# A change to a kernel

A Trainium2 kernel in raw Bass. Each change is traced through the code before it is run; then its result is given, and at the end why.

## The inputs

From the reference program:

~~~python
D_MODEL = 1024
BATCH = 1
SEQ = 1024
DEPTH = 1
GRID_W = 64
CTX_LEN = 256
D_MIX = D_MODEL
D_MLSTM = D_MIX // 2
D_CONV = D_MIX - D_MLSTM
M_HEADS = 4
V_DIM = D_MLSTM // M_HEADS
QK_DIM = V_DIM // 2
D_QK = M_HEADS * QK_DIM
N_GATES = 4 * M_HEADS
CHUNK = 128
CONV_WIDTH = 31
N_EXPERTS = 64
TOP_K = 8
D_EXPERT = D_MODEL // 4
D_SHARED = D_EXPERT
ROUTE_SCALE = 2.5
EXPERT_BLOCK = 128
EPS = 1e-6
IN_SPLITS = (D_QK, 2 * D_QK, 2 * D_QK + D_MLSTM, 2 * D_QK + 2 * D_MLSTM,
             2 * D_QK + 2 * D_MLSTM + N_GATES, 2 * D_QK + 2 * D_MLSTM + N_GATES + D_CONV)
D_IN = 2 * D_QK + 2 * D_MLSTM + N_GATES + 2 * D_CONV
CHUNK_2 = 64
LEFT_CHUNKS = 8
BAND = LEFT_CHUNKS + 1
ATTN_HEADS = 8
HEAD_DIM = 64
D_ATTN = ATTN_HEADS * HEAD_DIM
MAX_REL = 256
REL_FUTURE = CHUNK_2 - 1
N_REL = REL_FUTURE + MAX_REL + 1
D_SSM = D_MODEL // 2
SSM_GROUP = 16
SSM_GROUPS = D_SSM // SSM_GROUP
SSM_STATE = 64
STEP_MIN = 0.001
STEP_MAX = 0.1
N_BRANCH = 2
N_GROUPS = 4
TOP_K_2 = 2
def setup_inputs(seed=0):
    out = dict(first_inputs(seed))
    for name, value in second_inputs(seed + 1).items():
        if name != "x":
            out[name + "_2"] = value
    return out
def setup_inputs(seed=0):
    import zlib
    import numpy as np
    out = dict(_drawn_inputs(seed))
    spreads = {}
    factors = {'conv_ln_b': 2.819,
     'mix_norm_gain_2': 3.657,
     'b_gate_2': 8.0,
     'q_gain_2': 8.0,
     'k_gain_2': 5.985,
     'rel_bias_2': 5.44,
     'ssm_lambda_re_2': 64.0,
     'ssm_log_step_2': 18.887,
     'ssm_b_re_2': 31.728,
     'ssm_b_im_2': 24.624,
     'ssm_c_re_2': 28.848,
     'ssm_c_im_2': 24.952,
     'b_glu_2': 23.275,
     'group_bias_2': 46.705,
     'expert_bias_2': 33.413,
     'ssm_lambda_im_2': 6.289,
     'ffn_norm_gain_2': 4.721}
    for name, (base, spread) in spreads.items():
        noise = np.random.default_rng([zlib.crc32(name.encode()), seed]).standard_normal(out[name].shape)
        drawn = base * np.exp(spread * noise) if base else spread * noise
        out[name] = jnp.asarray(drawn.astype(out[name].dtype))
    for name, factor in factors.items():
        out[name] = (out[name] * factor).astype(out[name].dtype)
    return out
~~~

## The kernel

This version passes the check below. Parts that the changes do not touch are left out, as marked.

~~~python
import math
from contextlib import ExitStack
import concourse.bass as bass
from concourse import mybir
F32 = mybir.dt.float32
F32R = mybir.dt.float32r
I32 = mybir.dt.int32
ACT = mybir.ActivationFunctionType
ALU = mybir.AluOpType
AX_X = mybir.AxisListType.X
P = 128
D = 1024
KD = D // P
# ... lines 14 to 43 left out
    def link(self, eng, ins):
        self.then(ins)
        self.wait(eng)
# ... lines 47 to 51 left out
    sb = lambda name, shape, dt=F32: nc.alloc_sbuf_tensor(name, shape, dt)
    s.psum = nc.alloc_psum_tensor("psum", [P, 8 * 512], F32)
    s.bank = [s.psum[:, i * 512:(i + 1) * 512] for i in range(8)]
    s.ident = sb("ident", [P, P])
# ... lines 56 to 72 left out
    s.act_c = Chain(nc, "act_own")
# ... lines 74 to 90 left out
def stage_condition(s):
    nc, A = s.nc, s.A
    with nc.sbuf_tensor("v1", [P, P], F32) as v1, nc.sbuf_tensor("v2", [18, P], F32) as v2, \
            nc.sbuf_tensor("v3", [TAPS * KC, P], F32) as v3, \
            nc.sbuf_tensor("wada", [P, 2, KD, D], F32) as wada, \
            nc.sbuf_tensor("c_part", [P, 2, D], F32) as part:
# ... lines 97 to 200 left out
class LaterSections:
    TILES, KH = 8, KD // 2
    def __init__(self, s, at, slots, part, gain_row):
        self.s, self.at, self.slots, self.part, self.gain_row = s, at, slots, part, gain_row
# ... lines 205 to 226 left out
    def multiply(self, dve, q):
        s, c = self.s, self.s.dve_c
        j, kh = divmod(q, 2)
        dve.wait_ge(self.ada_in[q % 2], 16 * (q // 2 + 1))
        if kh == 0 and j >= 2:
            dve.wait_ge(self.tile_done, self.at[j - 2] + 1)
        to = self.part[:, j % 2, :]
        for k in range(self.KH):
            w, scale = self.slots[q % 2][:, k, :], s.cond[:, kh * self.KH + k, 0:1]
            if kh == 0 and k == 0:
                c.link(dve, dve.tensor_scalar(to, w, scale, None, ALU.mult))
            else:
                c.link(dve, dve.scalar_tensor_tensor(to, w, scale, to, ALU.mult, ALU.add))
        dve.sem_inc(self.ada_used, 1)
# ... lines 241 to 265 left out
def stage_norm(s, name, src, n_tiles, dst, gain, shift, loaded=None, rows_to=None, sums=None, keep=None):
    nc = s.nc
    G = min(4, n_tiles)
    with nc.sbuf_tensor(f"{name}_sq", [P, 2, D], F32) as sq, \
            nc.sbuf_tensor(f"{name}_xn", [P, n_tiles, D], F32) as xn, \
            nc.sbuf_tensor(f"{name}_ss", [P, n_tiles], F32) as ss, \
            nc.sbuf_tensor(f"{name}_rs", [P, n_tiles], F32) as rs:
        summed, inverted, rooted = sem(s, f"{name}_summed"), sem(s, f"{name}_inverted"), sem(s, f"{name}_rooted")
        normed, turned, moved_a, moved_v = (sem(s, f"{name}_{x}") for x in ("normed", "turned", "moved_a", "moved_v"))
# ... lines 275 to 334 left out
def stage_norm_rows(s, name, dst, gain, shift, rows_to, keep):
    nc = s.nc
    G = 4
    with nc.sbuf_tensor(f"{name}_xn", [P, NT, D], F32) as xn, nc.sbuf_tensor(f"{name}_gain", [P, D], F32) as gain_row, \
            nc.sbuf_tensor(f"{name}_shift", [P, D], F32) as shift_row, \
            nc.sbuf_tensor(f"{name}_ss", [P, NT], F32) as ss, nc.sbuf_tensor(f"{name}_rs", [P, NT], F32) as rs:
        inverted, rooted, spread = sem(s, f"{name}_inverted"), sem(s, f"{name}_rooted"), sem(s, f"{name}_spread")
        scaled, normed_v, normed_p = (sem(s, f"{name}_{x}") for x in ("scaled", "normed_v", "normed_p"))
        turned, moved_a, moved_v, kept, src_kept, shift_set = (sem(s, f"{name}_{x}") for x in ("turned", "moved_a", "moved_v", "kept", "src_kept", "shift_set"))
# ... lines 344 to 351 left out
        with nc.Block() as block:
# ... lines 353 to 362 left out
            def _(act):
                act.wait_ge(inverted, 1)
                act.activation(rs[:, :], ss[:, :], ACT.Sqrt).then_inc(rooted, 1)
                if shift:
                    act.wait_ge(spread, 2)
                    act.activation(whole(shift_row[:, :]), split(s.psum[:, 1024:2048]), ACT.Copy).then_inc(shift_set, 1)
                for i in range(1, KD * NT // G, 2):
                    g, k = divmod(i, KD)
                    act.wait_ge(turned, i + 1)
                    act.activation(dst[:, k, g * G * P:(g + 1) * G * P], s.bank[i % 8][:, 0:G * P], ACT.Copy).then_inc(moved_a, 1)
# ... lines 373 to 381 left out
            def _(dve):
# ... lines 383 to 399 left out
                for i in range(0, KD * NT // G, 2):
                    g, k = divmod(i, KD)
                    dve.wait_ge(turned, i + 1)
                    dve.tensor_copy(dst[:, k, g * G * P:(g + 1) * G * P], s.bank[i % 8][:, 0:G * P]).then_inc(moved_v, 1)
            @block.tensor
            def _(pe):
# ... lines 406 to 410 left out
                for i in range(KD * NT // G):
# ... lines 412 to 420 left out
                    last.then_inc(turned, 1)
# ... lines 422 to 427 left out
    for j, before in reversed(list(enumerate((8, 10, 12, 14, 16, 18, 42, 45)))):
        plan.insert(before, ("ada", j, 0))
    return plan
def stage_project(s):
# ... lines 432 to 441 left out
    with nc.sbuf_tensor("w_ring", [P, 2, KD, 512], F32) as ring:
# ... lines 443 to 449 left out
        with nc.Block() as block, nc.sbuf_tensor("b_gt", [P, 2, N_GT], F32) as b_gt, \
                nc.sbuf_tensor("w_gt", [P, KD, N_GT], F32) as w_gt, \
                nc.sbuf_tensor("ada_slot", [P, KD // 2, 512], F32) as slot, nc.sbuf_tensor("ada_part", [P, 2, 512], F32) as part, \
# ... lines 453 to 513 left out
            def _(dve):
# ... lines 515 to 518 left out
                for i, (kind, a, n) in enumerate(plan):
# ... lines 520 to 534 left out
                    elif kind == "v":
                        moved = dve.tensor_tensor(s.v_aug[:, a, :, 0:DV], bank[:, :].rearrange("p (h v) -> p h v", h=H1),
                                                  b_v.rearrange("p (h v) -> p h v", h=H1), ALU.add)
                    elif kind == "gt":
                        moved = dve.tensor_tensor(s.gates[:, a, :], bank[:, 0:N_GT], b_gt[:, 0, :], ALU.add)
# ... lines 540 to 545 left out
                    else:
# ... lines 547 to 551 left out
                        moved = dve.scalar_tensor_tensor(to, bank[:, :].rearrange("p (r w) -> p r w", w=GRID), bias,
# ... lines 553 to 557 left out
            def _(act):
                n_sig = 0
                for i, (kind, a, n) in enumerate(plan):
# ... lines 561 to 567 left out
                    if kind == "kt":
                        act.activation(s.k_tok[:, a, :], bank[:, 0:2 * P], ACT.Copy).then_inc(moved_a, 1)
# ... lines 570 to 587 left out
def stage_gates(s):
    nc = s.nc
    V = {n: nc.sbuf_tensor(f"g_{n}", [P, STEPS, 2, H1], F32) for n in ("LI", "FG", "AB", "MN", "BT", "TOT", "CM", "MT", "tmp", "tmp2")}
    with ExitStack() as ctx:
# ... lines 592 to 598 left out
        with nc.Block() as block:
            @block.vector
            def _(dve):
# ... lines 602 to 613 left out
                dve.tensor_tensor(flat(V["FG"]), flat(V["MN"]), flat(V["AB"]), ALU.subtract).then_inc(lf_ready, 1)
# ... lines 615 to 620 left out
                dve.tensor_tensor(flat(s.E), flat(V["LI"]), flat(V["BT"]), ALU.subtract).then_inc(e_ready, 1)
# ... lines 622 to 656 left out
            def _(pe):
# ... lines 658 to 663 left out
                pe.transpose(s.bank[3][0:NCOL, 0:P], flat(s.E), s.ident[:, :]).then_inc(e_turned, 1)
                pe.wait_ge(scans_ready, 2)
                pe.transpose(s.bank[4][:, 0:NCOL], ET[:, 1, :], s.ident[0:NCOL, 0:NCOL])
                pe.transpose(s.bank[4][:, P:P + NCOL], ET[:, 2, :], s.ident[0:NCOL, 0:NCOL]).then_inc(scans_turned, 1)
                pe.wait_ge(mt_ready, 1)
                pe.transpose(s.bank[5][0:NCOL, 0:P], flat(V["tmp"]), s.ident[:, :]).then_inc(mt_turned, 1)
            @block.gpsimd
            def _(pool):
                pool.wait_ge(e_ready, 1)
                pool.partition_all_reduce(flat(s.EM), flat(s.E), P, bass.bass_isa.ReduceOp.max).then_inc(e_max, 1)
# ... lines 674 to 676 left out
    sb = lambda name, shape: s.mixer.enter_context(nc.sbuf_tensor(name, shape, F32))
# ... lines 678 to 694 left out
    s.E, s.EM, s.MX, s.EI, s.EN, s.WS, s.EA = (sb(n, [P, STEPS, 2, H1]) for n in ("E", "EM", "MX", "EI", "EN", "WS", "EA"))
# ... lines 696 to 865 left out
def stage_mix(s):
    nc, A = s.nc, s.A
    N = 512
    with nc.sbuf_tensor("sqh", [P, NT, D_V], F32) as sqh, nc.sbuf_tensor("norm_g", [P, D_V], F32) as norm_g, \
# ... lines 870 to 872 left out
        h_ready, turned, moved_v, moved_a = (sem(s, f"x_{x}") for x in ("h_ready", "turned", "moved_v", "moved_a"))
        mean_done, centred, squared, var_done, y_inv, y_root, y_ready = (sem(s, f"x_{x}") for x in ("mean_done", "centred", "squared", "var_done", "y_inv", "y_root", "y_ready"))
        with nc.Block() as block:
# ... lines 876 to 885 left out
            def _(pe):
# ... lines 887 to 897 left out
                for i in range(2 * H1):
# ... lines 899 to 905 left out
                    last.then_inc(turned, 1)
            @block.vector
            def _(dve):
# ... lines 909 to 935 left out
                for i in range(0, 2 * H1, 2):
                    g, k = divmod(i, H1)
                    dve.wait_ge(turned, i + 1)
                    dve.tensor_copy(s.hT[:, k, g * N:(g + 1) * N], s.bank[4 + i % 4][:, :]).then_inc(moved_v, 1)
            @block.scalar
            def _(act):
# ... lines 942 to 949 left out
                for i in range(1, 2 * H1, 2):
                    g, k = divmod(i, H1)
                    act.wait_ge(turned, i + 1)
                    act.activation(s.hT[:, k, g * N:(g + 1) * N], s.bank[4 + i % 4][:, :], ACT.Copy).then_inc(moved_a, 1)
# ... lines 954 to 959 left out
class Post:
    def __init__(self, s, name, y, post, stack, loaded=None, x_back=None):
# ... lines 962 to 964 left out
        self.ss = stack.enter_context(s.nc.sbuf_tensor(f"{name}_pss", [P, NT], F32))
# ... lines 966 to 968 left out
    def scalar(self, act, t):
        one = self.ss[:, t:t + 1]
        act.activation(self.sq[:, 0, :], self.y[:, t % self.slots, :], ACT.Square, accum_out=one).then_inc(self.summed, 1)
        act.wait_ge(self.inverted, t + 1)
        act.activation(one, one, ACT.Sqrt).then_inc(self.rooted, 1)
# ... lines 974 to 986 left out
    def vector(self, dve, t):
        one = self.ss[:, t:t + 1]
        dve.wait_ge(self.summed, t + 1)
        self.s.dve_c.link(dve, dve.tensor_scalar(one, one, 1.0 / D, EPS, ALU.mult, ALU.add))
        dve.reciprocal(one, one).then_inc(self.inverted, 1)
        dve.wait_ge(self.rooted, t + 1)
        y = self.y[:, t % self.slots, :]
        dve.scalar_tensor_tensor(y, y, one, self.gain, ALU.mult, ALU.mult).then_inc(self.scaled, 1)
# ... lines 995 to 999 left out
def stage_out(s, name, src_T, src_low, w_src, post, x_src=None, bias_src=None, src_high=None):
    nc = s.nc
    with ExitStack() as stack:
        sb = lambda n, shape: stack.enter_context(nc.sbuf_tensor(f"{name}_{n}", shape, F32))
# ... lines 1004 to 1017 left out
        R = lambda ap: ap.bitcast(F32R)
        inline = Post(s, name, y, post, stack, (x_in, 16 * NT)) if post is not None else None
        def src_part(eng, k):
            eng.wait_ge(src_cut, k + 1)
            eng.tensor_tensor(R(src_low[:, k, :]), src_T[:, k, :], src_high[:, k, :], ALU.subtract).then_inc(src_ready[k % 2], 1)
        with nc.Block() as block:
# ... lines 1024 to 1051 left out
            def _(act):
                for k in range(KD):
                    act.activation(R(src_high[:, k, :]), src_T[:, k, :], ACT.Copy).then_inc(src_cut, 1)
                    if k % 2 == 1:
                        act.wait_ge(w_in[k // 2], 16)
                        act.activation(R(w_high[:, k - 1:k + 1, :]), w[:, k - 1:k + 1, :], ACT.Copy).then_inc(w_cut, 1)
# ... lines 1058 to 1076 left out
            def _(dve):
                for k in range(0, KD, 2):
                    src_part(dve, k)
                    dve.wait_ge(w_cut, k // 2 + 1)
                    dve.tensor_tensor(R(w_low[:, k:k + 2, :]), w[:, k:k + 2, :], w_high[:, k:k + 2, :], ALU.subtract).then_inc(w_ready, 1)
# ... lines 1082 to 1098 left out
class Moe:
    def __init__(self, s, name, E, K, F):
        self.name, self.E, self.K, self.F = name, E, K, F
        self.NB = T * K // P + E
# ... lines 1103 to 1120 left out
    def load(self, sp, e, r):
        w_gate, w_up, w_down = self.sources
        for part, src in ((self.GATE, w_gate), (self.UP, w_up)):
            sp.dma_start(self.raw[r][:, part], src[bass.ds(e, 1), :, :].rearrange("o (p k) f -> p (o k f)", p=P)).then_inc(self.w_in[r], 16)
        sp.dma_start(self.raw[r][:, self.DOWN].rearrange("p (k d) -> p k d", d=D),
                     w_down[bass.ds(e, 1), :, :].rearrange("o (k p) d -> p (o k) d", p=P)).then_inc(self.w_in[r], 16)
def stage_route1(s, mo, gate, mask, shared):
    nc, A = s.nc, s.A
    E = mo.E
    with nc.sbuf_tensor("w_router", [P, KD, E], F32) as w, nc.sbuf_tensor("b_router", [P, E], F32) as b, \
            nc.sbuf_tensor("score", [P, NT, E], F32) as score, nc.sbuf_tensor("biased", [P, NT, E], F32) as biased, \
            nc.sbuf_tensor("rest", [P, NT, E], F32) as rest, nc.sbuf_tensor("top", [P, NT, 8], F32) as top, \
            nc.sbuf_tensor("wsum", [P, NT], F32) as wsum:
        w_in, logits_done, scored = sem(s, "r_w_in"), sem(s, "r_logits_done"), sem(s, "r_scored")
        with nc.Block() as block:
            @block.sync
            def _(sp):
                sp.dma_start(w[:, :, :], A["w_router"][0].rearrange("(p k) e -> p k e", p=P)).then_inc(w_in, 16)
                sp.dma_start(b[:, :], A["b_router"][0:1, :].to_broadcast([P, E])).then_inc(w_in, 16)
                shared.load(sp)
            @block.tensor
            def _(pe):
                pe.wait_ge(w_in, 32)
                for t in range(NT):
                    for k in range(KD):
                        last = pe.matmul(s.bank[0][:, t * E:(t + 1) * E], s.hT[:, k, t * P:(t + 1) * P], w[:, k, :],
# ... lines 1147 to 1149 left out
            def _(act):
                act.wait_ge(logits_done, 1)
                act.activation(score[:, :, :], s.bank[0][:, :].rearrange("p (t e) -> p t e", e=E), ACT.Sigmoid).then_inc(scored, 1)
# ... lines 1153 to 1169 left out
def stage_dispatch(s, mo, gate, mask, start, idx_g, idx_s, row_w, side=None):
    nc = s.nc
    E, K, NB, name = mo.E, mo.K, mo.NB, mo.name
    with nc.sbuf_tensor(f"{name}_key", [P, NT, E], F32) as key, nc.sbuf_tensor(f"{name}_blocks", [P, E], F32) as blocks, \
            nc.sbuf_tensor(f"{name}_before", [P, NT + 1, E], F32) as before, nc.sbuf_tensor(f"{name}_ends", [P, E + 1], F32) as ends, \
            nc.sbuf_tensor(f"{name}_base", [P, E], F32) as base, nc.sbuf_tensor(f"{name}_keys", [P, NT, 8], F32) as keys, \
            nc.sbuf_tensor(f"{name}_dest", [P, NT, K], I32) as dest, nc.sbuf_tensor(f"{name}_pair", [P, NT, K, 3], F32) as pair, \
            nc.sbuf_tensor(f"{name}_hit", [P, E], F32) as hit, nc.sbuf_tensor(f"{name}_tok_i", [P, NT], I32) as tok_i, \
# ... lines 1178 to 1180 left out
        scattered, read_back, turned, iotas = (sem(s, f"{name}_{x}") for x in ("scattered", "read_back", "tab_turned", "iotas"))
        with nc.Block() as block:
# ... lines 1183 to 1194 left out
            def _(sp):
# ... lines 1196 to 1200 left out
                if side:
                    side.store(sp)
# ... lines 1203 to 1206 left out
            def _(pe):
                pe.matmul(s.bank[0][:, 0:NT * E], s.tri_le[:, :], mask[:, :, :].rearrange("p t e -> p (t e)"), start=True, stop=True)
                pe.matmul(s.bank[1][:, 0:NT * E], s.ones[:, :], mask[:, :, :].rearrange("p t e -> p (t e)"), start=True, stop=True).then_inc(ranks_done, 1)
                if side:
                    side.tensor(pe)
                pe.wait_ge(read_back, 16)
                for c in range(3):
                    last = pe.transpose(s.bank[2][:, c * P:c * P + NB], back[0:NB, :, c], s.ident[0:NB, 0:NB])
                last.then_inc(turned, 1)
            @block.scalar
            def _(act):
                if side:
                    side.scalar(act)
            @block.vector
            def _(dve):
# ... lines 1222 to 1234 left out
                c.link(dve, dve.tensor_copy(before[:, 1:NT + 1, :], s.bank[1][:, 0:NT * E].rearrange("p (t e) -> p t e", t=NT)))
# ... lines 1236 to 1239 left out
                c.link(dve, dve.tensor_tensor_scan(ends[:, 1:E + 1], s.ones[:, 0:E], blocks[:, :], 0.0, ALU.mult, ALU.add))
                c.then(dve.tensor_copy(start[:, :], ends[:, :]))
                c.link(dve, dve.tensor_scalar(base[:, :], ends[:, 0:E], float(P), None, ALU.mult))
                tiles = [P, NT, E]
                c.link(dve, dve.tensor_tensor(before[:, 0:NT, :], before[:, 0:NT, :], base[:, :].rearrange("p (o e) -> p o e", o=1).to_broadcast(tiles), ALU.add))
                c.link(dve, dve.tensor_tensor(key[:, :, :], s.bank[0][:, 0:NT * E].rearrange("p (t e) -> p t e", t=NT), before[:, 0:NT, :], ALU.add))
                c.link(dve, dve.tensor_tensor(key[:, :, :], key[:, :, :], mask[:, :, :], ALU.mult))
                for t in range(NT):
                    c.link(dve, dve.max(keys[:, t, :], key[:, t, :]))
                    c.then(dve.tensor_scalar(dest[:, t, :], keys[:, t, 0:K], -1.0, None, ALU.add))
                    for k in range(K):
# ... lines 1251 to 1256 stand in the diff
                c.then(dve.memset(idx_g[:, NB:NB + 2], T))
                c.then(dve.tensor_copy(idx_g[:, 0:NB], s.bank[2][:, 0:NB]))
                c.then(dve.tensor_copy(idx_s[:, 1:NB + 1], s.bank[2][:, P:P + NB]))
                c.then(dve.memset(row_w[:, 0:1], 0.0))
                c.then(dve.tensor_copy(row_w[:, 1:NB + 1], s.bank[2][:, 2 * P:2 * P + NB]))
                c.wait(dve)
def stage_experts(s, mo, start, idx_g, idx_s, row_w):
    nc = s.nc
    E, F, NB, name = mo.E, mo.F, mo.NB, mo.name
    KF = F // P
    R = lambda ap: ap.bitcast(F32R)
    with ExitStack() as stack:
        sb = lambda n, shape, dt=F32: stack.enter_context(nc.sbuf_tensor(f"{name}_{n}", shape, dt))
        for r in range(2, mo.RAW):
            mo.add_slot(s, r)
        raw, low, w_in = mo.raw, mo.low, mo.w_in
# ... lines 1273 to 1279 stand in the diff
        gu_done, silu_ready, hid_ready, hid_turned = (sem(s, f"{name}_{x}") for x in ("gu_done", "silu_ready", "hid_ready", "hid_turned"))
        hh_ready, hl_ready, down_done, y_ready, added = (sem(s, f"{name}_{x}") for x in ("hh_ready", "hl_ready", "down_done", "y_ready", "added"))
        w_high, w_low = sem(s, f"{name}_w_high"), sem(s, f"{name}_w_low")
# ... lines 1283 to 1302 stand in the diff
                for e in range(2, mo.RAW):
                    mo.load(sp, e, e)
                with sp.Fori(1, E // 4) as ep:
                    for b in range(4):
                        sp.wait_ge(down_done, first_block(sp, 4 * ep + b - 3) + HEAD)
                        mo.load(sp, 4 * ep + b, b)
            @block.gpsimd
            def _(pool):
                def gather(g):
# ... lines 1312 to 1314 left out
                    pool.indirect_dma_start(xg[:, :], None, mo.rows, bass.IndirectOffsetOnAxis(ap=ig_now[:, 0:1], axis=0),
                                            bounds_check=T - 1, oob_is_err=False).then_inc(gathered, 16)
# ... lines 1317 to 1319 left out
                    pool.wait_ge(is_set, g + 1)
                    pool.wait_ge(y_ready, g + 1)
                    pool.sem_inc(y_seen, 1)
                    pool.indirect_dma_start(mo.acc, bass.IndirectOffsetOnAxis(ap=is_now[:, 0:1], axis=0), y_blk[:, :], None,
                                            compute_op=ALU.add).then_inc(added, 16)
                def one(g):
                    scatter(g)
# ... lines 1327 to 1336 stand in the diff
                gather(0)
                pool.wait_ge(y_zero, 1)
                pool.dma_start(mo.acc[T:T + P, :], y_blk[:, :]).then_inc(added, 16)
                pool.wait_ge(turned, 2)
                pool.wait_ge(gathered, 16)
                gather(1)
                experts(pool, expert)
                end = first_block(pool, E)
                scatter(end)
                pool.wait_ge(gathered, 16 * (end + 2))
                pool.wait_ge(added, 16 * (end + 2))
            @block.tensor
# ... lines 1349 to 1435 stand in the diff
                experts(act, expert)
                weigh(first_block(act, E))
            @block.vector
            def _(dve):
                def cut(e, r):
                    for i, part in enumerate(PARTS):
                        dve.wait_ge(w_high, 3 * e + i + 1)
                        dve.tensor_tensor(R(low[r][:, part]), raw[r][:, part], high[r % mo.HIGH][:, part], ALU.subtract).then_inc(w_low, 1)
                def take(g, i):
# ... lines 1445 to 1469 stand in the diff
                take(0, 1)
# ... lines 1471 to 1476 stand in the diff
        self.ws, self.wsd = tensor("ws", [P, 2, KD, F1]), tensor("wsd", [P, self.KF, D])
        self.silu, self.hid, self.y = tensor("sh_silu", [P, 2, 512]), tensor("sh_hid", [P, self.KF, T]), tensor("sh_y", [P, self.Y, D])
        self.w_in, self.gu_done, self.silu_ready, self.hid_ready, self.down_done, self.moved = (
            sem(s, f"sh_{x}") for x in ("w_in", "gu_done", "silu_ready", "hid_ready", "down_done", "moved"))
        self.stored = [sem(s, f"sh_stored{i}") for i in range(self.Y)]
    def load(self, sp):
        A = self.s.A
        for i, n in enumerate(("ws_gate", "ws_up")):
# ... lines 1485 to 1493 left out
    def tensor(self, pe):
        s, KF = self.s, self.KF
        pe.wait_ge(self.w_in, 48)
        for i in range(2 * KF):
            n, f = divmod(i, KF)
            if i >= 2:
                pe.wait_ge(self.hid_ready, i - 1)
            for g in range(2):
# ... lines 1502 to 1504 left out
                last.then_inc(self.gu_done, 1)
        for i in range(2 * NT):
            t, n = divmod(i, 2)
            if t % 4 == 0:
                pe.wait_ge(self.hid_ready, KF * (t // 4 + 1))
            if i >= 2:
                pe.wait_ge(self.moved, i - 1)
            for f in range(KF):
                last = pe.matmul(s.bank[6 + i % 2], self.hid[:, f, t * P:(t + 1) * P], self.wsd[:, f, n * 512:(n + 1) * 512],
                                 start=(f == 0), stop=(f == KF - 1))
            last.then_inc(self.down_done, 1)
    def scalar(self, act):
        for i in range(2 * self.KF):
            act.wait_ge(self.gu_done, 2 * i + 1)
# ... lines 1519 to 1531 stand in the diff
            if t >= self.Y:
                dve.wait_ge(self.stored[t % self.Y], 16 * (t // self.Y))
            dve.tensor_copy(self.y[:, t % self.Y, n * 512:(n + 1) * 512], self.s.bank[6 + i % 2]).then_inc(self.moved, 1)
def ffn1(s):
    nc, A = s.nc, s.A
    mo = Moe(s, "moe1", E1, TOP1, F1)
    gain, shift = (lambda k: s.mod[:, 3, k, 0:1]), (lambda k: s.mod[:, 2, k, 0:1])
    x_kept = nc.dram_tensor("x1_kept", (T, D), F32, kind="Internal").ap()
    stage_norm_rows(s, "norm_f", s.hT, gain, shift, mo.rows, x_kept)
    with ExitStack() as tables:
        tab = lambda name, shape, dt: tables.enter_context(nc.sbuf_tensor(name, shape, dt))
        start = tab("start1", [P, mo.E + 1], I32)
# ... lines 1544 to 1546 left out
        with ExitStack() as routing:
            gate, mask = (routing.enter_context(nc.sbuf_tensor(n, [P, NT, mo.E], F32)) for n in ("gate1", "mask1"))
# ... lines 1549 to 1585 left out
N_REL = FUTURE + MAX_REL + 1
REXT = P - 1 + KEYS
GRP, SG, SP_ = 32, 16, 64
GG = GRP // 2
# ... lines 1590 to 1595 left out
class RelativeBias:
    LO = P - 1 - FUTURE
    def __init__(self, s, stack):
# ... lines 1599 to 1601 left out
        self.row = stack.enter_context(s.nc.sbuf_tensor("rext", [H2, REXT + 1], F32))
# ... lines 1603 to 1613 left out
    def extend(self, dve):
        row, lo, hi = self.row, self.LO, self.LO + N_REL
        dve.wait_ge(self.rel_in, 16)
        dve.tensor_copy(row[:, 0:lo], row[:, lo:lo + 1].to_broadcast([H2, lo])).then_inc(self.ext_ready, 1)
        dve.tensor_copy(row[:, hi:REXT + 1], row[:, hi - 1:hi].to_broadcast([H2, REXT + 1 - hi])).then_inc(self.ext_ready, 1)
# ... lines 1619 to 1622 left out
class SsmParameters:
# ... lines 1624 to 1626 left out
        sb = lambda name, shape: stack.enter_context(s.nc.sbuf_tensor(name, shape, F32))
# ... lines 1628 to 1644 left out
    def sub(self, dve, o, a, b):
        self.s.dve_c.link(dve, dve.tensor_tensor(o, a, b, ALU.subtract))
# ... lines 1647 to 1655 left out
    def load(self, sp):
# ... lines 1657 to 1660 left out
        for r, n in enumerate(("ssm_b_re_2", "ssm_b_im_2")):
            sp.dma_start(self.B[:, r, :, :], A[n][0].rearrange("(g two) p c -> (two p) g c", two=2)).then_inc(self.b_in, 16)
        for r, n in enumerate(("ssm_c_re_2", "ssm_c_im_2")):
# ... lines 1664 to 1667 left out
    def tensor(self, pe):
        pe.wait_ge(self.spread, 1)
        pe.wait_ge(self.ins, 48)
        for i in range(3):
            last = pe.transpose(self.s.bank[4][:, i * GG:(i + 1) * GG], self.lam[:, i, :], self.s.ident[0:GG, 0:GG])
        last.then_inc(self.lam_turned, 1)
        pe.wait_ge(self.c_in, 16 * 2 * GG)
        for i in range(4):
            last = pe.transpose(self.s.bank[5][:, i * P:(i + 1) * P], self.X[:, i, :], self.s.ident[:, :])
        last.then_inc(self.c_turned, 1)
    def exponent(self, act):
        c = self.s.act_c
# ... lines 1680 to 1709 left out
        for part in TWO_PI:
# ... lines 1711 to 1755 left out
def stage_qkv(s, qT, kT, v_tok, q_tok, k_tok, bias, ssm):
# ... lines 1757 to 1759 left out
    with nc.sbuf_tensor("w2_ring", [P, 2, KD, 512], F32) as ring, nc.sbuf_tensor("qk_ss", [P, 2, NT * H2], F32) as ss:
        w_ready = [sem(s, f"a_w{i}") for i in range(3)]
        done, copied_v, copied_a, squared, inverted, rooted = (sem(s, f"a_{x}") for x in ("done", "copied_v", "copied_a", "squared", "inverted", "rooted"))
        normed, turned, moved_v, moved_a = (sem(s, f"a_{x}") for x in ("normed", "turned", "moved_v", "moved_a"))
        sq = (qT, kT)
        flat = lambda x: x[:, :, :].rearrange("p a b -> p (a b)")
        with nc.Block() as block:
# ... lines 1767 to 1777 left out
            def _(pe):
# ... lines 1779 to 1790 left out
                for i in range(16):
# ... lines 1792 to 1798 left out
                    last.then_inc(turned, 1)
# ... lines 1800 to 1806 left out
            def _(dve):
# ... lines 1808 to 1832 left out
                for i in range(0, 16, 2):
                    g, m, n = i // 8, (i % 8) // 2, i % 2
                    dve.wait_ge(turned, i + 1)
# ... lines 1836 to 1838 left out
            def _(act):
                def copies(g):
                    for t in range(1, NT, 2):
                        act.wait_ge(done, g * NT + t + 1)
                        act.activation(toks[g][:, t, :], s.bank[(g * NT + t) % 4], ACT.Copy).then_inc(copied_a, 1)
# ... lines 1844 to 1852 left out
                act.activation(s.gain_q[:, :], s.vec2[:, 16:17], ACT.Copy, scale=HD ** -0.5).then_inc(s.gain_q_set, 1)
                act.wait_ge(s.gain_q_set, 1)
                for i in range(1, 16, 2):
                    g, m, n = i // 8, (i % 8) // 2, i % 2
                    act.wait_ge(turned, i + 1)
                    act.activation((qT, kT)[g][:, m, n * 512:(n + 1) * 512], s.bank[4 + i % 4], ACT.Copy,
                                   scale=s.gain_q[:, :] if g == 0 else s.vec2[:, 17:18]).then_inc(moved_a, 1)
def stage_attention(s, qT, kT, v_tok, bias, y_tok, yT):
# ... lines 1861 to 1863 left out
    with nc.sbuf_tensor("lg", [P, 2, KEYS], F32) as lg, nc.sbuf_tensor("pr", [P, 2, KEYS], F32) as pr, \
            nc.sbuf_tensor("prT", [P, 2, KEYS], F32) as prT, nc.sbuf_tensor("mx", [P, 2, 4], F32) as mx:
        scored, biased, maxed, exped, turned, moved, attended, taken = (sem(s, f"t_{x}") for x in ("scored", "biased", "maxed", "exped", "turned", "moved", "attended", "taken"))
# ... lines 1867 to 1870 left out
        with nc.Block() as block:
            @block.tensor
            def _(pe):
# ... lines 1874 to 1886 left out
                for u, (i, h) in enumerate(units):
# ... lines 1888 to 1893 left out
                    last.then_inc(turned, 1)
# ... lines 1895 to 1939 left out
            def _(act):
                def exp(u):
                    n, _ = span(units[u][0])
                    act.wait_ge(maxed, u + 1)
                    if u >= 2:
                        act.wait_ge(turned, u - 1)
# ... lines 1946 to 1949 left out
                for u, (i, h) in enumerate(units):
                    n, _ = span(i)
                    act.wait_ge(turned, u + 1)
                    if u >= 2:
                        act.wait_ge(attended, u - 1)
                    act.activation(prT[:, u % 2, 0:n], s.psum[:, 2048:2048 + n], ACT.Copy).then_inc(moved, 1)
# ... lines 1956 to 1961 left out
        sb = lambda name, shape: ctx.enter_context(nc.sbuf_tensor(name, shape, F32))
# ... lines 1963 to 1974 left out
def stage_ssm_tables(s, t):
    nc, A = s.nc, s.A
    V, WT, TM, EC, ES, MG, dskip = t["V"], t["WT"], t["TM"], t["EC"], t["ES"], t["MG"], t["dskip"]
    with ExitStack() as ctx:
        sb = lambda name, shape: ctx.enter_context(nc.sbuf_tensor(name, shape, F32))
# ... lines 1980 to 1989 left out
        with nc.Block() as block:
# ... lines 1991 to 2035 left out
            def _(act):
                for i in range(8):
                    act.wait_ge(k_done, i + 1)
                    act.activation(K16[:, groups_of(i), :], s.bank[i][0:SG, :].rearrange("p (g n) -> p g n", g=4), ACT.Copy).then_inc(k_moved, 1)
                for i in range(8):
                    act.wait_ge(w_turned, i + 1)
                    act.activation(WT[:, :, :].rearrange("p a n -> p (a n)")[:, i * 512:(i + 1) * 512], s.bank[i], ACT.Copy).then_inc(w_moved, 1)
            @block.vector
            def _(dve):
# ... lines 2045 to 2054 left out
                while n < NCH:
                    part = lambda i: tmp[i][:, 0:GG * n].rearrange("p (g c) -> p g c", g=GG)
# ... lines 2057 to 2065 left out
def stage_ssm(s, t, yT):
    nc, A = s.nc, s.A
    V, WT, TM, EC, ES, MG, R, SP, dskip = (t[n] for n in ("V", "WT", "TM", "EC", "ES", "MG", "R", "SP", "dskip"))
# ... lines 2069 to 2079 left out
    with nc.Block() as block:
# ... lines 2081 to 2141 left out
        def _(dve):
# ... lines 2143 to 2150 left out
            for i in range(8):
# ... lines 2152 to 2159 left out
                dve.tensor_tensor(R[:, 1, gs, :], t0, t1, ALU.subtract).then_inc(rotated, 1)
# ... lines 2161 to 2203 left out
        sb = lambda name, shape: ctx.enter_context(nc.sbuf_tensor(name, shape, F32))
# ... lines 2205 to 2211 left out
        t["R"] = sb("ssm_R", [P, 2, GG, NCH])
        t["rot"] = sb("ssm_rot", [P, 512])
        stage_ssm(s, t, yT)
def stage_branches(s, yaT, ysT, mT):
    nc, A = s.nc, s.A
    with nc.sbuf_tensor("h_high", [P, KD, T], F32) as h_high, nc.sbuf_tensor("gw_high", [P, 2, KD, 2, P], F32) as w_high, \
            nc.sbuf_tensor("wb_ring", [P, 2, KD, P], F32) as wb, \
            nc.sbuf_tensor("branch_sig", [P, 2, 2, 512], F32) as sig, nc.sbuf_tensor("branch_tmp", [P, 2, 512], F32) as tmp:
# ... lines 2220 to 2226 left out
        R = lambda ap: ap.bitcast(F32R)
        with nc.Block() as block:
# ... lines 2229 to 2264 left out
            def _(act):
                def cut(m):
                    act.wait_ge(w_ready[m % 2], 48 * (m // 2 + 1))
                    if m >= 2:
                        act.wait_ge(merged, 2 * (m - 1))
                    act.activation(R(w_high[:, m % 2]), w[:, m % 2], ACT.Copy).then_inc(w_cut, 1)
                cut(0)
                for k in range(KD):
                    act.activation(R(h_high[:, k, :]), s.hT[:, k, :], ACT.Copy).then_inc(h_cut, 1)
# ... lines 2274 to 2285 left out
            def _(dve):
                c = s.dve_c
                def take_low(m):
                    dve.wait_ge(w_cut, m + 1)
                    dve.tensor_tensor(R(w_low[:, m % 2]), w[:, m % 2], w_high[:, m % 2], ALU.subtract).then_inc(w_low_ready, 1)
                take_low(0)
                for k in range(KD):
                    dve.wait_ge(h_cut, k + 1)
                    dve.tensor_tensor(R(s.hT_cut[:, k, :]), s.hT[:, k, :], h_high[:, k, :], ALU.subtract).then_inc(h_low_ready, 1)
# ... lines 2295 to 2305 left out
def stage_route2(s, mo, gate, mask):
    nc, A = s.nc, s.A
    NL = NG2 + E2
    with nc.sbuf_tensor("w_r2", [P, KD, NL], F32) as w, nc.sbuf_tensor("b_r2", [P, NL], F32) as b, \
# ... lines 2310 to 2315 left out
        one = lambda x, n: x.rearrange("p (t o) -> p t o", o=1).to_broadcast([P, NT, n])
# ... lines 2317 to 2446 left out
~~~

## The check

Each version is built for the chip and then run in the instruction-level simulator with its race detector on. The run must end, and the outputs must be finite and agree with the reference within bounds. A version can fail by a data race, a semaphore race, a deadlock, NaN or inf, wrong values, a read of memory that it has not written, or a refusal by the build. The simulator fills memory that was never written with NaN and refuses most reads of bytes that still belong to an earlier tile. The race detector takes semaphore waits and drains, with what follows from them, as order. Queue order serves between TensorE's matmuls and transposes, except in the row-tile case below; on another engine it does not order a compute instruction's write after an earlier compute instruction's read, whatever the distance. It also counts as data races, when nothing orders them, two engines on one PSUM bank and 32-partition quadrant, reads included; two matmuls from different row tiles of one tiling mode into one bank and quadrant; and two Pool instructions in which different Q7 cores both read or both write the same 16 partitions, the cores being counted from each operand's start partition. A wait on an engine's compute instruction covers its earlier compute instructions. Most reads of SBUF or PSUM bytes last written under another tensor's name are refused, padding included.

## Change 1, to the kernel above

~~~diff
--- before.py
+++ after.py
@@ -1251,6 +1251,8 @@
                         c.link(dve, dve.scalar_tensor_tensor(hit[:, :], key[:, t, :], keys[:, t, k:k + 1], gate[:, t, :],
                                                              ALU.is_equal, ALU.mult, accum_out=pair[:, t, k, 2:3]))
                     dve.sem_inc(keys_ready, 1)
+                    if side and t in side.AFTER:
+                        side.multiply(dve, side.AFTER.index(t))
                 if side:
                     side.vector(dve)
                 dve.wait_ge(turned, 1)
@@ -1273,7 +1275,7 @@
         high = [nc.alloc_sbuf_tensor_at(f"{name}_high{h}", [P, 6144], F32, offset=s.x_at + h * 6144 * 4) for h in range(mo.HIGH)]
         xg, y_blk = sb("xg", [P, D]), sb("y_blk", [P, D])
         xg_high, xg_low = sb("xg_high", [P, KD, P]), sb("xg_low", [P, KD, P])
-        silu, hid = sb("silu", [P, KF, P]), sb("hid", [P, KF, P])
+        silu, hid = sb("silu", [P, F]), sb("hid", [P, F])
         hid_high, hid_low = sb("hid_high", [P, KF, P]), sb("hid_low", [P, KF, P])
         ig_now, is_now = sb("ig_now", [P, 1], I32), sb("is_now", [P, 1], I32)
         gathered, turned, xh_ready, xl_ready = (sem(s, f"{name}_{x}") for x in ("gathered", "turned", "xh_ready", "xl_ready"))
@@ -1283,20 +1285,22 @@
         ig_set, is_set, blank, y_zero, by_zero = (sem(s, f"{name}_{x}") for x in ("ig_set", "is_set", "blank", "y_zero", "by_zero"))
         ig_seen, y_seen, w_seen = (sem(s, f"{name}_{x}") for x in ("ig_seen", "y_seen", "w_seen"))
         HEAD = 1
-        bgu, bh, bx = s.bank[0:2], s.bank[2:4], s.bank[4:6]
+        bgu, bh, bx = s.bank[0], s.bank[2], s.bank[4:6]
         by = s.bank[6:8]
         both_y = s.psum[:, 6 * 512:8 * 512]
-        gate_up = lambda t, k, f: t[:, 0:4096].rearrange("p (u k f) -> p u k f", u=2, k=KD)[:, :, k, f * P:(f + 1) * P]
+        gate_up = lambda t, k: t[:, 0:4096].rearrange("p (u k f) -> p u k f", u=2, k=KD)[:, :, k, :]
         down = lambda t, f, n: t[:, 4096 + f * D + n * 512:4096 + f * D + (n + 1) * 512]
         PARTS = (mo.GATE, mo.UP, mo.DOWN)
         def first_block(eng, e):
             return eng.value_load(start[0:1, bass.ds(e, 1)], min_val=0, max_val=NB)
         def experts(eng, one):
             with eng.Fori(0, E // 4 - 1) as ep:
+                end = None
                 for b in range(4):
-                    one(4 * ep + b, b, ep, False)
+                    end = one(4 * ep + b, b, ep, False, end)
+            end = None
             for b in range(4):
-                one(E - 4 + b, b, E // 4 - 1, b == 3)
+                end = one(E - 4 + b, b, E // 4 - 1, b == 3, end)
         with nc.Block() as block:
             @block.sync
             def _(sp):
@@ -1327,10 +1331,12 @@
                     pool.wait_ge(turned, 2 * (g + 2))
                     pool.wait_ge(gathered, 16 * (g + 2))
                     gather(g + 2)
-                def expert(e, b, ep, last):
-                    lo, hi = first_block(pool, e), first_block(pool, e + 1)
+                def expert(e, b, ep, last, lo):
+                    lo = first_block(pool, e) if lo is None else lo
+                    hi = first_block(pool, e + 1)
                     with pool.Fori(lo, hi) as g:
                         one(g)
+                    return hi
                 pool.memset(xg[:, :], 0.0).then_inc(blank, 1)
                 pool.memset(y_blk[:, :], 0.0).then_inc(y_zero, 1)
                 pool.wait_ge(blank, 1)
@@ -1349,87 +1355,89 @@
             def _(pe):
                 for counter in (gu_done, down_done):
                     pe.sem_inc(counter, HEAD)
-                def turn(g):
-                    pe.wait_ge(gathered, 16 * (g + 1))
-                    for k in range(KD):
-                        last = pe.transpose(bx[k // 4][:, (k % 4) * P:(k % 4 + 1) * P], xg[:, k * P:(k + 1) * P], s.ident[:, :])
-                        if k % 4 == 3:
-                            last.then_inc(turned, 1)
-                def turn_hidden(g, f):
-                    pe.wait_ge(hid_ready, 2 * g + f + 1)
-                    pe.transpose(bh[f][:, 0:P], hid[:, f, :], s.ident[:, :]).then_inc(hid_turned, 1)
+                def turn(k):
+                    last = pe.transpose(bx[k // 4][:, (k % 4) * P:(k % 4 + 1) * P], xg[:, k * P:(k + 1) * P], s.ident[:, :])
+                    if k % 4 == 3:
+                        last.then_inc(turned, 1)
                 def one(g, r, h, e):
                     w_hi, w_lo = high[h], low[r]
                     pe.wait_ge(xh_ready, 2 * (g + 1))
                     pe.wait_ge(xl_ready, 2 * (g + 1))
+                    to = bgu.rearrange("p (u f) -> p u f", u=2)
+                    for k in range(KD):
+                        x_hi, x_lo = R(xg_high[:, k, :]), R(xg_low[:, k, :])
+                        pe.matmul(to, x_hi, R(gate_up(w_hi, k)), start=(k == 0), stop=False)
+                        pe.matmul(to, x_hi, R(gate_up(w_lo, k)), start=False, stop=False)
+                        last = pe.matmul(to, x_lo, R(gate_up(w_hi, k)), start=False, stop=(k == KD - 1))
+                    last.then_inc(gu_done, 1)
+                    pe.wait_ge(gathered, 16 * (g + 2))
+                    for k in range(6):
+                        turn(k)
+                    pe.wait_ge(hid_ready, g + 1)
                     for f in range(KF):
-                        to = bgu[f][:, 0:2 * P].rearrange("p (u f) -> p u f", u=2)
-                        for k in range(KD):
-                            x_hi, x_lo = R(xg_high[:, k, :]), R(xg_low[:, k, :])
-                            pe.matmul(to, x_hi, R(gate_up(w_hi, k, f)), start=(k == 0), stop=False)
-                            pe.matmul(to, x_hi, R(gate_up(w_lo, k, f)), start=False, stop=False)
-                            last = pe.matmul(to, x_lo, R(gate_up(w_hi, k, f)), start=False, stop=(k == KD - 1))
-                        last.then_inc(gu_done, 1)
-                    turn_hidden(g, 0)
-                    turn(g + 1)
-                    turn_hidden(g, 1)
+                        last = pe.transpose(bh[:, f * P:(f + 1) * P], hid[:, f * P:(f + 1) * P], s.ident[:, :])
+                    last.then_inc(hid_turned, 1)
+                    for k in range(6, KD):
+                        turn(k)
                     pe.wait_ge(y_ready, g + 1)
                     pe.wait_ge(w_low, 3 * e + 3)
+                    pe.wait_ge(hh_ready, g + 1)
                     for f in range(KF):
-                        pe.wait_ge(hh_ready, 2 * g + f + 1)
-                        pe.wait_ge(hl_ready, 2 * g + f + 1)
                         for n in range(2):
-                            h_hi, h_lo = R(hid_high[:, f, :]), R(hid_low[:, f, :])
-                            pe.matmul(by[n][:, :], h_hi, R(down(w_hi, f, n)), start=(f == 0), stop=False)
-                            pe.matmul(by[n][:, :], h_hi, R(down(w_lo, f, n)), start=False, stop=False)
-                            last = pe.matmul(by[n][:, :], h_lo, R(down(w_hi, f, n)), start=False, stop=(f == KF - 1))
+                            pe.matmul(by[n][:, :], R(hid_high[:, f, :]), R(down(w_hi, f, n)), start=(f == 0), stop=False)
+                            pe.matmul(by[n][:, :], R(hid_high[:, f, :]), R(down(w_lo, f, n)), start=False, stop=False)
+                    pe.wait_ge(hl_ready, g + 1)
+                    for f in range(KF):
+                        for n in range(2):
+                            last = pe.matmul(by[n][:, :], R(hid_low[:, f, :]), R(down(w_hi, f, n)), start=False, stop=(f == KF - 1))
                     last.then_inc(down_done, 1)
-                def expert(e, b, ep, last):
-                    lo, hi = first_block(pe, e), first_block(pe, e + 1)
+                def expert(e, b, ep, last, lo):
+                    lo = first_block(pe, e) if lo is None else lo
+                    hi = first_block(pe, e + 1)
                     pe.wait_ge(w_low, 3 * e + 2)
                     pe.sem_inc(w_seen, 1)
                     with pe.Fori(lo, hi) as g:
                         one(g, b, b % mo.HIGH, e)
-                turn(0)
+                    return hi
+                pe.wait_ge(gathered, 16)
+                for k in range(KD):
+                    turn(k)
                 experts(pe, expert)
             @block.scalar
             def _(act):
-                def cut(e, r, ep, lo):
+                def cut(e, r, ep, parts):
                     act.wait_ge(w_in[r], 16 * mo.N_LOAD * (ep + 1))
-                    for i, part in enumerate(PARTS):
-                        if lo is not None and i == 0:
-                            act.wait_ge(gu_done, 2 * lo + HEAD)
-                        if lo is not None and i == 2:
-                            act.wait_ge(down_done, lo + HEAD)
+                    for part in parts:
                         act.activation(R(high[r % mo.HIGH][:, part]), raw[r][:, part], ACT.Copy).then_inc(w_high, 1)
                 def take(g, i):
                     act.wait_ge(turned, 2 * g + i + 1)
                     act.activation(R(xg_high[:, 4 * i:4 * i + 4, :]), bx[i].rearrange("p (k n) -> p k n", k=4), ACT.Copy).then_inc(xh_ready, 1)
-                def take_hidden(g, f):
-                    act.wait_ge(hid_turned, 2 * g + f + 1)
-                    act.activation(R(hid_high[:, f, :]), bh[f][:, 0:P], ACT.Copy).then_inc(hh_ready, 1)
                 def weigh(g):
                     act.wait_ge(down_done, g + HEAD)
                     act.wait_ge(added, 16 * (g + 1))
                     act.activation(y_blk[:, :], both_y, ACT.Copy, scale=row_w[:, bass.ds(g, 1)]).then_inc(y_ready, 1)
                 def one(g):
-                    act.wait_ge(gu_done, 2 * g + 1 + HEAD)
-                    act.activation(silu[:, 0, :], bgu[0][:, 0:P], ACT.Silu).then_inc(silu_ready, 1)
                     weigh(g)
-                    act.wait_ge(gu_done, 2 * g + 2 + HEAD)
-                    act.activation(silu[:, 1, :], bgu[1][:, 0:P], ACT.Silu).then_inc(silu_ready, 1)
-                    take_hidden(g, 0)
+                    act.wait_ge(gu_done, g + 1 + HEAD)
+                    act.activation(silu[:, :], bgu[:, 0:F], ACT.Silu).then_inc(silu_ready, 1)
                     take(g + 1, 0)
-                    take_hidden(g, 1)
+                    act.wait_ge(hid_turned, g + 1)
+                    act.activation(R(hid_high[:, :, :]), bh[:, 0:F].rearrange("p (k n) -> p k n", k=KF), ACT.Copy).then_inc(hh_ready, 1)
                     take(g + 1, 1)
-                def expert(e, b, ep, last):
-                    lo, hi = first_block(act, e), first_block(act, e + 1)
+                def expert(e, b, ep, last, lo):
+                    r, er = (b + 1) % 4, ep + (b == 3)
                     if not last:
-                        cut(e + 1, (b + 1) % 4, ep + (b == 3), lo)
+                        cut(e + 1, r, er, PARTS[0:2])
+                    lo = first_block(act, e) if lo is None else lo
+                    if not last:
+                        act.wait_ge(down_done, lo + HEAD)
+                        cut(e + 1, r, er, PARTS[2:3])
+                    hi = first_block(act, e + 1)
                     with act.Fori(lo, hi) as g:
                         one(g)
-                s.act_c.link(act, act.activation(silu[:, 0, :], s.ident[:, :], ACT.Silu))
-                cut(0, 0, 0, None)
+                    return hi
+                s.act_c.link(act, act.activation(silu[:, 0:P], s.ident[:, :], ACT.Silu))
+                cut(0, 0, 0, PARTS)
                 take(0, 0)
                 take(0, 1)
                 act.wait_ge(by_zero, 1)
@@ -1445,25 +1453,21 @@
                     dve.wait_ge(xh_ready, 2 * g + i + 1)
                     k = slice(4 * i, 4 * i + 4)
                     dve.tensor_tensor(R(xg_low[:, k, :]), bx[i].rearrange("p (k n) -> p k n", k=4), xg_high[:, k, :], ALU.subtract).then_inc(xl_ready, 1)
-                def take_hidden(g, f):
-                    dve.wait_ge(hh_ready, 2 * g + f + 1)
-                    dve.tensor_tensor(R(hid_low[:, f, :]), bh[f][:, 0:P], hid_high[:, f, :], ALU.subtract).then_inc(hl_ready, 1)
-                def multiply(g, f):
-                    dve.wait_ge(silu_ready, 2 * g + f + 1)
-                    dve.tensor_tensor(hid[:, f, :], bgu[f][:, P:2 * P], silu[:, f, :], ALU.mult).then_inc(hid_ready, 1)
                 def one(g):
-                    multiply(g, 0)
-                    multiply(g, 1)
-                    take_hidden(g, 0)
+                    dve.wait_ge(silu_ready, g + 1)
+                    dve.tensor_tensor(hid[:, :], bgu[:, F:2 * F], silu[:, :], ALU.mult).then_inc(hid_ready, 1)
                     take(g + 1, 0)
-                    take_hidden(g, 1)
+                    dve.wait_ge(hh_ready, g + 1)
+                    dve.tensor_tensor(R(hid_low[:, :, :]), bh[:, 0:F].rearrange("p (k n) -> p k n", k=KF), hid_high[:, :, :], ALU.subtract).then_inc(hl_ready, 1)
                     take(g + 1, 1)
-                def expert(e, b, ep, last):
-                    lo, hi = first_block(dve, e), first_block(dve, e + 1)
+                def expert(e, b, ep, last, lo):
                     if not last:
                         cut(e + 1, (b + 1) % 4)
+                    lo = first_block(dve, e) if lo is None else lo
+                    hi = first_block(dve, e + 1)
                     with dve.Fori(lo, hi) as g:
                         one(g)
+                    return hi
                 dve.memset(both_y, 0.0).then_inc(by_zero, 1)
                 cut(0, 0)
                 take(0, 0)
@@ -1471,6 +1475,7 @@
                 experts(dve, expert)
 class Shared:
     KF, Y = F1 // P, 4
+    AFTER = (2, 4, 5, 6)
     def __init__(self, s, mo, buffers):
         tensor = lambda n, shape: buffers.enter_context(s.nc.sbuf_tensor(n, shape, F32))
         self.s, self.mo = s, mo
@@ -1519,13 +1524,13 @@
             if i >= 2:
                 act.wait_ge(self.hid_ready, i - 1)
             act.activation(self.silu[:, i % 2, :], self.s.bank[2 + 2 * (i % 2)], ACT.Silu).then_inc(self.silu_ready, 1)
+    def multiply(self, dve, i):
+        n, f = divmod(i, self.KF)
+        dve.wait_ge(self.gu_done, 2 * i + 2)
+        dve.wait_ge(self.silu_ready, i + 1)
+        dve.tensor_tensor(self.hid[:, f, n * 512:(n + 1) * 512], self.s.bank[3 + 2 * (i % 2)], self.silu[:, i % 2, :],
+                          ALU.mult).then_inc(self.hid_ready, 1)
     def vector(self, dve):
-        for i in range(2 * self.KF):
-            n, f = divmod(i, self.KF)
-            dve.wait_ge(self.gu_done, 2 * i + 2)
-            dve.wait_ge(self.silu_ready, i + 1)
-            dve.tensor_tensor(self.hid[:, f, n * 512:(n + 1) * 512], self.s.bank[3 + 2 * (i % 2)], self.silu[:, i % 2, :],
-                              ALU.mult).then_inc(self.hid_ready, 1)
         for i in range(2 * NT):
             t, n = divmod(i, 2)
             dve.wait_ge(self.down_done, i + 1)
~~~

### Trace

1. Hunks in order.
 - Dispatch: DVE calls `side.multiply` after tiles in `AFTER`.
 - `silu`, `hid` become [P, F], the same bytes.
 - `bgu` is bank 0 only, `bh` bank 2 only; `gate_up` loses `f`; `experts` passes the previous `hi` on as `lo`.
 - Pool: `expert` reuses `lo`.
 - PE: one gate/up group of 512 columns, `turn(k)` split 6 + 2, hidden transposes together, down matmuls reordered; `gu_done`, `hid_ready`, `hid_turned`, `hh_ready`, `hl_ready` count one per block.
 - ACT: `cut` by parts, its `gu_done` wait gone, `weigh` first.
 - DVE: one multiply and one low cut per block; `cut` ahead of the value loads.
 - `Shared`: `AFTER`, `multiply`, shorter `vector`.

2. Shapes. F = 256, KD = 8: `t[:, 0:4096]` is 2 x 8 x 256, so `gate_up(t, k)` is [P, 2, 256], 512 columns. `bgu.rearrange("p (u f) -> p u f", u=2)` is 512 fp32, or 2048 bytes, exactly one bank, the limit of one matmul in the Trainium skill's PSUM page. Gate sits at 0:256 and up at 256:512, matching `bgu[:, 0:F]` and `bgu[:, F:2 * F]`. `hid[:, f * P:(f + 1) * P]` and `bh[:, 0:F]` split with k=2 match `hid_high`. The DVE operations each have one PSUM input and one SBUF input.

3. Accumulation. Gate/up: start at k=0, first matmul only; 24 matmuls then accumulate over the same 512 columns. Down: `by[0]` and `by[1]` are different banks; each gets start at f=0 on its first high product, then w_lo, f=1, and finally both `hid_low` products, stop at f=1. All six products per bank are present: hi*hi, hi*lo, lo*hi for two f. The two hidden transposes share bank 2 in disjoint columns and accumulate nothing, so cleared bits do no harm.

4. Counts. PE starts `gu_done` and `down_done` at 1. Block 0 ends with `gu_done` 2; ACT waits g+1+HEAD = 2. Block 5: 7 and 7. `weigh(0)` waits `down_done` 1 and `added` 16, supplied by the head increment and Pool's `dma_start` into `mo.acc[T:T + P, :]`; `weigh(g)` waits g+1, the down result of g-1. The final `weigh(first_block(act, E))` has the same form. `turned` still rises at k=3 and k=7: the prologue gives 2, block 0 gives 3 and 4; `take(1, 0)` wants 3, `take(1, 1)` wants 4. Pool's `turned` 2*(g+2) is met after k=7.

5. Can one block lock up now that `weigh` comes first? ACT in one(g) needs down(g-1). PE's down(g-1) needs `y_ready` g, given by weigh(g-1); `hh_ready` g and `hl_ready` g, given by one(g-1) on ACT and DVE. ACT's take(g, 1) needs k=7 of turn(g), which PE issues before waiting for `y_ready`. `added` 16(g+1) needs scatter(g-1), and that needs only `y_ready` g. Middle, g=5: down(4), weigh(5), silu(5), multiply, hidden transposes, cuts, down(5). Every arrow goes forward.

6. Bank and buffer reuse.
 - Bank 0: gate/up of g+1 follows PE's `hid_ready` g+1, which implies the DVE read and, through `silu_ready`, the ACT read. Those two reads are serial.
 - Bank 2: DVE reads after `hh_ready`; PE rewrites after `hl_ready` of the block before.
 - Bank 4: ACT then DVE by `xh_ready`; rewritten only after `xl_ready` 2(g+1). Bank 5: k=4,5 may be written while bank 4 is read, a different bank; ACT reads bank 5 only at `turned` from k=7.
 - `silu`: ACT overwrites after `gu_done` of g, whose matmuls followed `hid_ready` g, so DVE's read is finished. `hid`: DVE overwrites after `silu_ready` g+1, behind a PE instruction later than the old transposes; matmuls complete in program order by the TensorE page.
 - `hid_high`: ACT waits `hid_turned` g+1, later than down(g-1), which had waited for `hl_ready`. `hid_low` follows `hh_ready`, so it is covered too.
 - `xg_high`, `xg_low`: written after `turned` increments that follow gate/up(g) in PE order.

7. Does ACT overwrite `high[(e+1) % 2]` gate/up too early without the `gu_done` wait? The old threshold was all groups of blocks below lo. ACT's own one(lo-1) already waited `gu_done` lo+HEAD, the same fact. If e-1 is empty, the most recent block is still lo-1. For lo=0 the old wait asked only for the head increment. The removed wait was therefore redundant.

8. DVE's read of `high` in cut(e-1)? It precedes DVE's one of any block of e-2, and ACT waits for results of those blocks; for a block of e-1, PE waited `w_low` 3(e-1)+2 first. With both experts empty neither ordering exists, but the old waits gave none either: their threshold also spoke only of blocks below lo. The change neither adds nor removes that exposure. The down part keeps `act.wait_ge(down_done, lo + HEAD)` ahead of its write.

9. The second `cut` call repeats the `w_in[r]` wait. Could the slot's next load meet it? Load e+5 waits for `down_done` of first_block(e+2). If e or e+1 is nonempty, a block at or past lo must finish, which needs ACT past this point. With both empty the first wait has the same exposure, as above. Closed as no new ordering loss. `w_high` still rises gate, up, down, three per expert.

10. Expert boundary deadlock? DVE in cut(e+1) waits for the down part, held on ACT by down(lo-1). That matmul needs DVE's one(lo-1), finished before this cut, and weigh(lo-1), also finished. It closes.

11. Carried `hi`. In the rolled loop `end = None` starts each trip, so b=0 loads afresh; b=1..3 take the `hi` loaded outside the inner Fori. The tail resets `end` too. ACT at b>0 uses `lo` before its inner loop. `start` is constant. Each expert returns `hi`; no stale bound from another `ep` trip arises.

12. Dispatch. `AFTER` has four entries, and 2*KF = 4: i=0 at t=2, 1 at t=4, 2 at t=5, 3 at t=6, all under NT=8. i=0 waits `gu_done` 2 and `silu_ready` 1. PE's groups need `w_in`, the rank matmuls and, from i=2, `hid_ready` i-1; ACT's silu needs the same. None needs later keys. PE's down part waits `moved`, made by `side.vector` after the loop, as DVE reaches it without any wait on down. Banks 3 and 5 are read by DVE while its dispatch data comes from banks 0 and 1; PE rewrites bank 3 at i=2 only after `hid_ready` 1. With `side=None` the new line is skipped. The multiply touches neither `key`, `hit` nor `keys`, and the chain's own waits remain around them.

13. Space: `silu` and `hid` keep 256 fp32 each and nothing is added. The warm-up `silu[:, 0:P]` matches the [P, P] identity and is linked.

14. Weighing: no step ended in a fault. The riskiest change is ACT's overwrite of the high gate/up halves without its explicit wait, closed by `act.wait_ge(gu_done, g + 1 + HEAD)` in the last preceding block. Remaining doubt lies in omitted lines and in register handling of the carried bound. The forecast is a pass.

Verdict before the run: it passes the check (chance of passing: 86 in 100).

### Result

The version passed the check. It also gave the right result on a Trainium2 chip.

## Why change 1 passed

A near version failed with a data race:

~~~text
RaceCondition: Single-core race (core 0)
READ(moe1_xg) without proper synchronization with prior op WRITE(moe1_xg) that updates moe1_gathered to 1552, but this READ only waited on moe1_gathered >= 1536 since its last clear or decrement (64 increments before that are not counted). The prior op is SDMA packets on SWDGE queue 0 (qPoolDynamic) engines 0,1,2,3,4,5,6,7,8,9,10,11,12,13,14,15 (#278 on engine 0).
[cut]
~~~

From that version to this one:

~~~diff
--- before.py
+++ after.py
@@ -1404,6 +1404,4 @@
                     turn(k)
                 experts(pe, expert)
-                turn(0)
-                experts(pe, expert)
             @block.scalar
             def _(act):
~~~

The tightest place is PE's read of `xg`. The new `turn(k)` carries no wait, whereas the old `turn(g)` began with one, so every use depends on a wait placed before it. Two lines do this: `pe.wait_ge(gathered, 16)` before the first eight turns, and `pe.wait_ge(gathered, 16 * (g + 2))` before `turn(0)` to `turn(5)` of each block. The last two turns follow in the same queue. In the other direction, Pool waits for `turned` at `2 * (g + 2)` before `gather(g + 2)`.

The near version had a bare `turn(0)` and a second `experts(pe, expert)` after the first. PE's last block had waited for 1536, which is 16 * 96, so g = 94 and the end is 95. Pool's `one(94)` then issues `gather(96)`, the 97th gather, which brings `gathered` to 1552. The extra `turn(0)` reads `xg` with nothing covering that write. The message names exactly that write and both counts; that the read is this transpose is the likely reading. Removing the two lines leaves no PE read after the last gather, for which Pool itself waits with `16 * (end + 2)`, again 1552. The deciding rule, that a read must be synchronized with the completion of the DMA that wrote its bytes, comes from the message and from the Trainium skill's DMA page.

The trace in hindsight. Step 5 overstates one point: the scatter of g-1 needs `is_set` at g as well as `y_ready` at g, by `pool.wait_ge(is_set, g + 1)`. Steps 4 to 7 decided it: counts, the block cycle, bank reuse and the dropped `gu_done` wait all recount correctly. The gap is the `gathered` wait, which left `turn` and moved into its callers; no step quotes it or counts it against Pool's gathers, though the near version breaks there. Steps 7 and 8 take the two-slot `high` ring from `mo.HIGH`, whose value is left out. Steps 8 and 9 speak of an exposure when neighbouring experts are empty; in this kernel it does not arise, since an omitted line of the dispatch, `dve.memset(blocks[:, :], 1.0)`, starts every expert at one block. The pass also settles step 14's doubt about the carried bound for the check.

To carry over. When a wait moves out of a helper into its callers, list every call and match the count waited for just before it with the newest DMA write into the buffer, including after the last loop trip.
